# A change to a kernel

A Trainium2 kernel in raw Bass. Each change is traced through the code before it is run; then its result is given, and at the end why.

## The inputs

From the reference program:

~~~python
D_MODEL = 1024
BATCH = 1
SEQ = 256
DEPTH = 2
GRID_W = 64
CTX_LEN = 256
HEAD_DIM = 64
ROPE_BASE = 10000.0
EPS = 1e-6
NEG_INF = -1e30
ATTN_SCALE = HEAD_DIM ** -0.5
Q_BLOCK = 128
CHUNK = 128
A_GROUPS = 4
A_GROUP_DIM = 128
A_WIDTH = A_GROUPS * A_GROUP_DIM
B_HEADS = 4
B_QK_WIDTH = 2 * B_HEADS * HEAD_DIM
B_V_DIM = 2 * HEAD_DIM
B_V_WIDTH = B_HEADS * B_V_DIM
KV_START = 2 * A_WIDTH + B_QK_WIDTH
EVEN_IN = 2 * A_WIDTH + 2 * B_QK_WIDTH + B_V_WIDTH
EVEN_OUT = A_WIDTH + B_V_WIDTH
C_HEADS = 16
C_KV_HEADS = 4
C_GROUP = C_HEADS // C_KV_HEADS
WINDOW = 128
C_Q_WIDTH = C_HEADS * HEAD_DIM
C_KV_WIDTH = C_KV_HEADS * HEAD_DIM
C_IN = C_Q_WIDTH + 2 * C_KV_WIDTH
FFN_HIDDEN = ((8 * D_MODEL + 3 * 256 - 1) // (3 * 256)) * 256
N_EVEN = (DEPTH + 1) // 2
N_ODD = DEPTH // 2
CHUNK_2 = 64
SWA_HEADS = 8
SWA_KV_HEADS = 2
SWA_GROUP = SWA_HEADS // SWA_KV_HEADS
SWA_WINDOW = 128
SWA_WIN_CHUNKS = (SWA_WINDOW + CHUNK_2 - 1) // CHUNK_2
RWKV_HEADS = 4
RWKV_W_RANK = 64
def setup_inputs(seed=0):
    out = dict(first_inputs(seed))
    for name, value in second_inputs(seed + 1).items():
        if name != "x":
            out[name + "_2"] = value
    return out
def setup_inputs(seed=0):
    import zlib
    import numpy as np
    out = dict(_drawn_inputs(seed))
    spreads = {}
    factors = {'norm1_g': 4.962,
     'norm2_g': 4.889,
     'sgu_b': 2.839,
     'diff_lq1': 8.0,
     'diff_lk1': 2.965,
     'diff_lq2': 2.913,
     'diff_subln_g': 6.918,
     'odd_sink': 8.0,
     'swa_sinks_2': 8.0,
     'rwkv_w_up_2': 4.546,
     'rwkv_a0_2': 8.0,
     'rwkv_k_k_2': 6.424,
     'rwkv_k_a_2': 4.824,
     'rwkv_gn_g_2': 5.117,
     'rwkv_gn_b_2': 8.0,
     'gate_bias_2': 4.828,
     'router_b_2': 5.618}
    for name, (base, spread) in spreads.items():
        noise = np.random.default_rng([zlib.crc32(name.encode()), seed]).standard_normal(out[name].shape)
        drawn = base * np.exp(spread * noise) if base else spread * noise
        out[name] = __import__('jax').numpy.asarray(drawn.astype(out[name].dtype))
    for name, factor in factors.items():
        out[name] = (out[name] * factor).astype(out[name].dtype)
    return out
~~~

## The kernel

This version passes the check below. Parts that the changes do not touch are left out, as marked.

~~~python
from contextlib import ExitStack
from itertools import product
import numpy as np
import concourse.bass as bass
from concourse import mybir
F32 = mybir.dt.float32
F32R = mybir.dt.float32r
U32 = mybir.dt.uint32
ALU = mybir.AluOpType
ACT = mybir.ActivationFunctionType
AX_X = mybir.AxisListType.X
P = 128
D = 1024
KD = D // P
T = 256
TC = 256
TT = T + TC
HD = 64
# ... lines 19 to 24 left out
TILES = [(k, rank, 1 if kind is HALF else n, kind) for k, (rank, kinds) in enumerate(ROUNDS) for n, kind in enumerate(kinds)]
# ... lines 26 to 34 left out
CHUNK = 4
RING = 17
SPLIT = 6
AHEAD = 4
BANKS = 6
# ... lines 40 to 46 left out
NARROW = 48
PREP_SLOTS, PREP_STORES = 6, 12
C_SWA, C_RWKV, C_FOX, C_DSA, C_GATE = 0, 768, 1792, 2564, 3272
# ... lines 50 to 56 stand in the diff
        ("sinks", 8), ("mu", 8), ("w0", 2), ("a0", 2), ("kk", 2), ("ka", 2), ("rk", 2), ("gng", 2), ("gnb", 2),
        ("fbias", 1), ("gate_b", 32), ("ln1g", 8), ("ln1b", 8), ("ln2g", 8), ("ln2b", 8), ("wa_up", 256), ("g_up", 256))]
CONST_COLS = [
    ("ident", 128), ("mean_d", 128), ("rows", 8), ("mean_e", 128), ("blk64", 128), ("rot", 128), ("dup0", 128), ("dup1", 128),
# ... lines 61 to 72 left out
X_MORE_AT = PO["sgu_b"][0] + (48 - PO["sgu_b"][0]) % 64
assert X_MORE_AT + (KD - X_LOW_TILES) * T <= PO["sgu_w"][1]
X_LOW_AT = CO["cos"][0] + (48 - CO["cos"][0] - NPAR) % 64
assert CO["cos"][0] <= X_LOW_AT and X_LOW_AT + X_LOW_TILES * T <= CO["band"][1]
FIRST_PAR, FIRST_CON = PO["final_g"][0], CO["mean_e"][0]
def constants():
    c = np.zeros((P, NCON), np.float32)
    def put(name, value):
        a, b = CO[name]
        c[:value.shape[0], a:b] = value.reshape(value.shape[0], -1)
# ... lines 83 to 87 left out
    put("blk64", (i // 64 == j // 64).astype(np.float32))
# ... lines 89 to 164 left out
    assert sum(n for kind, n in order if kind == "gate") == len(PAIRS) * KD
    assert sum(n for kind, n in order if kind == "branch") == len(PAIRS)
# ... lines 167 to 278 left out
def build(nc, stream, experts, params, consts, xin, final_rows, out):
    with ExitStack() as ctx:
        def sb(name, *shape, dt=F32):
            return ctx.enter_context(nc.sbuf_tensor(name, [P, *shape], dt))
        def sem(name):
            return ctx.enter_context(nc.semaphore(name))
# ... lines 285 to 288 left out
        with ExitStack() as weighing:
            weighing.enter_context(nc.sbuf_tensor("under_slots", [P, (RING + 2 * SPLIT) * CHUNK * P], F32))
            YEH = weighing.enter_context(nc.sbuf_tensor("YEH", [P, 2, D], F32R))
            YEL = weighing.enter_context(nc.sbuf_tensor("YEL", [P, 2, D], F32R))
        with ExitStack() as late:
            late.enter_context(nc.sbuf_tensor("under_late", [P, (RING + 2 * SPLIT) * CHUNK * P + KD * TT + NPAR + CO["rot"][0]], F32))
# ... lines 295 to 297 left out
        with ExitStack() as rounding:
            rounding.enter_context(nc.sbuf_tensor("under_rounded", [P, (RING + 2 * SPLIT) * CHUNK * P], F32))
            XR = rounding.enter_context(nc.sbuf_tensor("XR", [P, KD, TT], F32R))
        with ExitStack() as spare:
            spare.enter_context(nc.sbuf_tensor("under_x_low_more", [P, (RING + 2 * SPLIT) * CHUNK * P + KD * TT + X_MORE_AT], F32))
            X_LOW_MORE = spare.enter_context(nc.sbuf_tensor("X_LOW_MORE", [P, KD - X_LOW_TILES, T], F32R))
        with ExitStack() as second:
            second.enter_context(nc.sbuf_tensor("under_x_low", [P, (RING + 2 * SPLIT) * CHUNK * P + KD * TT + NPAR + X_LOW_AT], F32))
# ... lines 306 to 315 left out
        with ExitStack() as feed_forward:
            def ffb(name, *shape, dt=F32):
                return feed_forward.enter_context(nc.sbuf_tensor(name, [P, *shape], dt))
# ... lines 319 to 322 left out
        with ExitStack() as projecting:
            PH = projecting.enter_context(nc.sbuf_tensor("PH", [P, KD, TT], F32R))
            projecting.enter_context(nc.sbuf_tensor("gap0", [P, 4096], F32))
# ... lines 326 to 328 left out
        with ExitStack() as routing:
            def rtb(name, *shape, dt=F32):
                return routing.enter_context(nc.sbuf_tensor(name, [P, *shape], dt))
# ... lines 332 to 345 left out
            WEIGHT, SHARE = rtb("WEIGHT", 4), rtb("SHARE", 2, TOKEN_ROUNDS)
# ... lines 347 to 349 left out
        with ExitStack() as ending:
            ending.enter_context(nc.sbuf_tensor("under_tokens", [P, 2 * KD * TT], F32))
# ... lines 352 to 360 left out
        bank = [ctx.enter_context(nc.psum_tensor(f"bank{i}", [P, 512], F32)) for i in range(8)]
# ... lines 362 to 369 left out
        def pr(name, a=0, b=None):
            lo, hi = PO[name]
            return par[:, lo + a:(hi if b is None else lo + b)]
        def cn(name, a=0, b=None):
            lo, hi = CO[name]
            return con[:, lo + a:(hi if b is None else lo + b)]
# ... lines 376 to 384 left out
        def small(at, n):
            return smalls[:, at:at + n]
# ... lines 387 to 440 left out
        (SHD, LWV, AV, GV, CC, CX, KK, EC, EN, EX) = (view(W0 + 512 * n, 2, T) for n in range(10))
        DELTA = view(W0, KD, T)
        KNORM, RKK, BON = CX, SHD, view(W0 + 5120, 2, T)
# ... lines 444 to 454 left out
        YT = view(W0 + 5632, 2, T)
        YC, YS = view(W0 + 6656, 2, T), view(W0 + 7168, 2, T)
# ... lines 457 to 468 left out
        def pair(p):
# ... lines 470 to 514 left out
        gemm_done, gemm_free = sem("gemm_done"), sem("gemm_free")
# ... lines 516 to 541 left out
        rw_low, rw_asked, rw_given = sem("rw_low"), sem("rw_asked"), sem("rw_given")
# ... lines 543 to 586 left out
        def units_second(l):
# ... lines 588 to 594 left out
            for hp, qt, par in product(range(2), range(2), range(2)):
                h, b, nk = 2 * hp + par, par * HD, (qt + 1) * P
                us.append(unit(FQ[b:b + HD, hp, qt * P:nk], FK[b:b + HD, hp, 0:nk], nk,
                               cn("causal", qt * T, qt * T + nk), None,
                               [FV[:, t, h * HD:(h + 1) * HD] for t in range(qt + 1)],
                               CAT2[:, 6 + hp, qt * P:nk], bias=(h, qt), half=b))
# ... lines 601 to 610 left out
        def turned_in(kind, s, nk):
            if kind == "odd":
                return ET4[:, s % 4, 0:nk]
            slot = ET[:, s // 2 % 2, :]
# ... lines 615 to 620 stand in the diff
            return slice(n * HD, (n + 1) * HD)
        def head_cols(m):
            h = 2 * (m % 2) + m // 4
# ... lines 624 to 626 left out
        def _(sp):
# ... lines 628 to 632 left out
            def gate_fetched(g):
                if g in (0, PREP_ENDS[0], PREP_ENDS[1]):
                    sp.wait_ge(h_hi, PREP_PLACES[(0, PREP_ENDS[0], PREP_ENDS[1]).index(g)][4])
# ... lines 636 to 680 left out
            for p in range(TILE_PAIRS * EXPERTS):
# ... lines 682 to 703 left out
                sp.dma_start(pair(p), experts[bass.ds(which * TILE_PAIRS + r, 1)]).then_inc(piece_moved[p % PAIR_SLOTS], 16)
# ... lines 705 to 711 left out
        def _(pe):
# ... lines 713 to 719 left out
            def read_signal(ins):
                if st["free"]:
                    ins.then_inc(w_read, st["free"])
                    st["free"] = 0
            def mm(o, l, r, start, stop, end=False):
                ins = pe.matmul(o, l, r, start=start, stop=stop)
                if end:
                    ins.then_inc(gemm_done, 1)
# ... lines 728 to 730 left out
            def unit_begin():
                u = st["u"]
                if u >= BANKS:
                    pe.wait_ge(gemm_free, u - BANKS + 1)
# ... lines 735 to 742 left out
            def split_tile(o, hi, lo, k, fresh=False, hidden=False):
# ... lines 744 to 761 left out
                ins.then_inc(gemm_done, 1)
            def split_group(tts, hi, lo, fresh=True):
                units = [unit_begin()[:, 0:tt] for tt in tts]
                for kk in range(KD):
# ... lines 766 to 769 left out
                    for t, (o, tt) in enumerate(zip(units, tts)):
# ... lines 771 to 776 left out
                        if kk == KD - 1:
                            ins.then_inc(gemm_done, 1)
                    st["n"] += CHUNK
                    st["s"] += 1
            def early_group(ni):
                width = T if early_shift(ni) is None else T + 2
                units = [unit_begin()[:, 0:width] for _ in range(GROUP)]
                for kk in range(KD):
# ... lines 785 to 787 left out
                    for t, o in enumerate(units):
# ... lines 789 to 795 left out
                        if kk == KD - 1:
                            ins.then_inc(gemm_done, 1)
# ... lines 798 to 802 left out
            def early_tile(ni, o, width, last):
# ... lines 804 to 820 left out
                ins.then_inc(gemm_done, 1)
# ... lines 822 to 855 left out
            def split_tok_tiles(tiles, n, apart=False):
                hi, lo = (PHN, PLN) if apart else (PH, PL)
                units = [unit_begin()[:, 0:n * P] for _ in range(tiles)]
                for kk in range(KD):
# ... lines 860 to 864 left out
                    for t, o in enumerate(units):
# ... lines 866 to 871 left out
                        if kk == KD - 1:
                            ins.then_inc(gemm_done, 1)
# ... lines 874 to 912 left out
            def dup_unit(lhs, rhs, tt):
                b = unit_begin()
                mm(b[:, 0:tt], lhs, rhs, True, True, True)
# ... lines 916 to 919 left out
            def idle_products(ni, place):
# ... lines 921 to 923 left out
                pe.wait_ge(gemm_free, st["u"] - BANKS + 1)
                for _ in range(IDLE[ni][place]):
                    pe.matmul(b[:, 0:T], ident, cn("chunks", 0, T), start=True, stop=True)
            def route_sums():
                pe.wait_ge(gemm_free, st["u"])
# ... lines 929 to 955 left out
            def attention(us, kind, early, late=None):
                pairs, per = len(us) // 2, 2 if kind == "odd" else 1
                a0, t0, g0 = st["a"], st["t"], st["g"]
                def scores(p):
                    if p >= 2:
                        pe.wait_ge(at_e, a0 + 2 * p - 2)
                    for s in (2 * p, 2 * p + 1):
                        u = us[s]
                        ins = pe.matmul(bank[s % 4][:, 0:u["nk"]], u["q"], u["k"], start=True, stop=u["bias"] is None)
                        if u["bias"] is None:
                            ins.then_inc(at_s, 1)
                    for s in (2 * p, 2 * p + 1):
                        u, b = us[s], bank[s % 4]
                        if u["bias"] is not None:
                            h, qt = u["bias"]
                            pe.matmul(b[:, 0:u["nk"]], sel8[0:4, h, :], FC[0:4, 1, 0:u["nk"]], start=False, stop=False)
                            for kt in range(qt + 1):
                                ins = pe.matmul(b[:, kt * P:(kt + 1) * P], FC[0:4, 0, qt * P:(qt + 1) * P],
                                                sel8[0:4, h, :], start=False, stop=kt == qt)
# ... lines 975 to 982 stand in the diff
                            pe.wait_ge(at_n, a0 + 2 * p)
                            if p >= 2:
                                pe.wait_ge(at_tv, t0 + p - 1)
# ... lines 986 to 1000 left out
                    if p >= 2:
# ... lines 1002 to 1006 left out
                        for kt in range(keys_):
                            for s in shown:
                                u = us[s]
                                b, m = (0, P) if kind == "even" else (u["half"], HD)
                                ins = pe.matmul(pv_bank(kind)[b:b + m, 0:P], u["vals"][kt],
# ... lines 1012 to 1017 stand in the diff
                st["t"] += per * pairs
                st["g"] += pairs
                pe.wait_ge(at_out, st["g"])
# ... lines 1021 to 1348 left out
            for j in range(GROUP, 12):
                projection(TT)
                pe.wait_ge(gemm_free, tile_unit(j - GROUP) + 1)
# ... lines 1352 to 1401 left out
            for j in range(GROUP, 10 + GROUP):
                if j < 10:
                    projection(T)
                pe.wait_ge(gemm_free, u_q + tile_unit(j - GROUP) + 1)
# ... lines 1406 to 1418 left out
            for l in range(2):
# ... lines 1420 to 1445 left out
                pe.wait_ge(gemm_free, st["u"])
# ... lines 1447 to 1464 left out
                for src in (lambda j: KR[:, j, 0, :], lambda j: BH[:, j, :], lambda j: KH[:, j, :], lambda j: RP[:, 4 + j, :]):
# ... lines 1466 to 1469 left out
                    ins.then_inc(gemm_done, 1)
# ... lines 1471 to 1528 left out
                for c in range(4):
# ... lines 1530 to 1554 left out
                    for j, part, half in product(range(2), range(2), range(2)):
                        b0, n, m = half * HD, 2 * half + j, 4 * half + 2 * cp + j
                        o = b[b0:b0 + HD, j * 64:(j + 1) * 64]
                        if part == 0:
                            mm(o, SA[rb:rb + 64, n, :], MM[rb:rb + 64, m, HD:2 * HD], True, False)
                        else:
                            mm(o, TOK[3][rb:rb + 64, cp, head_cols(m)], MM[rb:rb + 64, m, 3 * HD:4 * HD],
# ... lines 1562 to 1568 stand in the diff
                gates(TAIL_GATES[2])
                ready_wait()
                branches(KD)
                mixed(l)
# ... lines 1573 to 1579 left out
        def _(act):
            st = dict(u=0, a=0, t=0, g=0, tmp=0, c=0, h=0, ada=0, p=0, pair=0, early=0)
            def f(o, i, fn, **kw):
                return nc.scalar.activation(o, i, fn, **kw)
            def copy_rows(rows, row):
                act.wait_ge(ada_row, st["ada"] + 1)
                f(row[:, :], rows[:, :], ACT.Copy).then_inc(ada_copied, 1)
                st["ada"] += 1
            def norm(ni, tt, high, bias, eps, begin, limits):
# ... lines 1589 to 1591 left out
                f(small(160, 1), pr("eps6"), ACT.Sqrt)
                for j in range(KD):
                    if layer_norm:
                        act.wait_ge(n_c, KD * (ni - 5) + j + 1)
                    else:
                        high_to(limits[j])
                        act.wait_ge(gemm_free, begin + j + 1)
                    f(SQ[:, j, 0:tt], X[:, j, 0:tt], ACT.Square).then_inc(n_sq, 1)
                norm_root(ni, tt, eps)
                norm_written(ni, tt, high, bias)
            def early_norm(ni, high, bias, eps, begin, limits):
                after = limits[-1]
                f(small(160, 1), pr("eps6"), ACT.Sqrt)
                for j in range(KD):
                    high_to(limits[min(j + 1, KD - 1)])
                    act.wait_ge(gemm_free, begin + j + 1)
# ... lines 1608 to 1612 left out
                    f(EARLY_HI[:, j, 0:T], X[:, j, 0:T], ACT.Copy, scale=early_gain(ni)[:, j:j + 1]).then_inc(early_hi, 1)
# ... lines 1614 to 1624 left out
                for j in range(KD):
# ... lines 1626 to 1628 left out
                    else:
                        act.wait_ge(gemm_done, begin + KD + EARLY_TILES)
                    if bias is None:
                        f(high[:, j, 0:T], X[:, j, 0:T], ACT.Copy).then_inc(n_a, 1)
                    else:
                        f(high[:, j, 0:T], SQ[:, j, 0:T], ACT.Identity, bias=bias(j, 0)).then_inc(n_a, 1)
# ... lines 1635 to 1637 left out
            def norm_root(ni, tt, eps):
                act.wait_ge(n_mm, ni + 1)
                if early_root(ni):
                    f(token_root[:, 0:tt // P], NORM[:, 0:tt // P], ACT.Sqrt, bias=eps).then_inc(n_root, 1)
                    return
                f(RS[:, 0:tt], (NORM if ni else FIRST_NORM)[:, 0:tt], ACT.Sqrt, bias=eps).then_inc(n_root, 1)
# ... lines 1644 to 1656 left out
            def x_written(ni, bias):
                for j in range(KD):
                    act.wait_ge(n_x, KD * ni + j + 1)
                    f(X[:, j, 0:T], SQ[:, j, 0:T], ACT.Identity, bias=bias(j, 0)).then_inc(n_out, 1)
                    if ni == 7:
                        f(token_rows(XEH, j), SQ[:, j, 0:T], ACT.Identity, bias=bias(j, 0)).then_inc(t_xh, 1)
            def attention(us, kind, gates_at=None):
                pairs, per = len(us) // 2, 2 if kind == "odd" else 1
                a0, t0, g0 = st["a"], st["t"], st["g"]
                def turned_copy(s):
# ... lines 1667 to 1676 left out
                    f(o, i, ACT.Copy).then_inc(at_tv, 1)
                for s in range(len(us)):
# ... lines 1679 to 1700 left out
                    if kind == "even":
                        if s == 3:
                            f(PH[:, 0:4, :], CAT0[:, 0:4, :], ACT.Copy).then_inc(a_hi, 1)
# ... lines 1704 to 1729 left out
            def diff_sqrt(n):
                h, cols = diff_part(n)
                act.wait_ge(diff_mean, n + 1)
                f(SQM[:, 4 + h, cols], DIFF(n), ACT.Sqrt, bias=pr("eps6")).then_inc(diff_root, 1)
            def diff_high(n):
                h, cols = diff_part(n)
                act.wait_ge(diff_normed, n + 1)
                f(PH[:, 4 + h, cols], CAT0[:, 4 + h, cols], ACT.Copy).then_inc(a_hi, 1)
            def gates(l, n):
                for p in range(st["p"], st["p"] + n):
# ... lines 1740 to 1744 left out
                    f(gate_slot(p), bank[6 + g % 2][:, 0:T], ACT.Tanh, scale=0.5,
                      bias=pr(f"gate_b_{l}", i * KD + j, i * KD + j + 1)).then_inc(gate_kept, 1)
                st["p"] += n
            def high_to(upto):
                while st["c"] < min(upto, CHUNKS):
# ... lines 1750 to 1753 left out
                    f(WH[:, s % SPLIT, :], ring[:, c % RING, :], ACT.Copy).then_inc(w_hi, 1)
                    for g in preps_of(c):
                        act.wait_ge(piece_moved[g % PREP_SLOTS], 48 * (g // PREP_SLOTS) + 16)
                        f(prep_high(g).bitcast(F32R), prep_low(g), ACT.Copy).then_inc(prep_hi, 1)
# ... lines 1758 to 1765 left out
            def ffn_part(c0, tt, last, between, early):
                u0 = st["u"]
                for q in range(FH):
# ... lines 1769 to 1772 left out
                    if early and q < EARLY_TILES // 2:
                        act.wait_ge(early_gate, st["early"] + q + 1)
                        f(TMP[:, q % 2, 0:T], TMP[:, q % 2, 0:T], ACT.Silu, bias=shifts_of[:, 4 * q:4 * q + 1]).then_inc(act_tmp, 1)
                    else:
                        act.wait_ge(gemm_done, u + 1)
                        if st["h"] + q >= 2:
                            act.wait_ge(h_lo, st["h"] + q - 1)
                        f(TMP[:, q % 2, 0:tt], bank[u % BANKS][:, 0:tt], ACT.Silu).then_inc(act_tmp, 1)
# ... lines 1781 to 1783 left out
                    else:
                        act.wait_ge(gemm_free, u + 2)
                    f((HH if tt == TT else HHN)[:, q, 0:tt], TMP[:, q % 2, 0:tt], ACT.Copy).then_inc(h_hi, 1)
# ... lines 1787 to 1799 left out
            def pairs_to(upto):
                while st["pair"] < upto:
# ... lines 1802 to 1806 left out
                    f(WHE[:, s % PAIR_SPLIT, :], pair(p), ACT.Copy).then_inc(pair_hi, 1)
                    st["pair"] += 1
            def gathered(g, n):
# ... lines 1810 to 1813 left out
                f((XEH if n < 2 * count else XEL)[:, at:at + blocks, 0:count, :],
                  gathered_bank(g, n)[:, :].rearrange("p (a b c) -> p a b c", a=blocks, b=count), ACT.Copy).then_inc(e_xe, 1)
            def hidden_high(k, q):
                w = unit_width(q)
                for i, side, kind in sides(k):
                    if kind is FULL:
                        act.wait_ge(e_turned, unit_count(k, q, i))
                        f(HEH[:, side, 2 * q:2 * q + w // P, :].rearrange("p a b -> p (a b)"), turned_bank(k, q, side)[:, 0:w],
                          ACT.Copy).then_inc(e_hh, 1)
# ... lines 1823 to 1827 left out
            def weighted_high(k, half):
                for i, side, kind in sides(k):
# ... lines 1830 to 1832 left out
                    f(YEH[:, i % 2, half * w:(half + 1) * w], down_bank(half, side)[:, 0:w], ACT.Copy,
                      scale=WEIGHT[:, i % 4:i % 4 + 1]).then_inc(e_yh, 1)
            def tokens_high(n):
                act.wait_ge(x_turned, n + 1)
                f(XTH[:, n // 2, n % 2 * 512:(n % 2 + 1) * 512], bank[n][:, :], ACT.Copy).then_inc(xt_hi, 1)
# ... lines 1838 to 1847 left out
            def token_round(k):
                for r in range(TILE_PAIRS):
# ... lines 1850 to 1854 left out
                    if k == 0 and r == 0:
                        for n in range(4):
                            tokens_high(n)
                            f(token_sum(n // 2, n % 2), by_halves(bank[n][:, :]), ACT.Copy).then_inc(t_begun, 1)
                    if k == 0 and r == 1:
                        act.wait_ge(top_v, 1)
                        f(EE[:, 0:2], EE[:, 0:2], ACT.Exp).then_inc(top_e, 1)
# ... lines 1862 to 1878 left out
            def experts():
# ... lines 1880 to 1885 left out
                for t in range(2):
                    act.wait_ge(z_var, t + 1)
                    f(ROOT[:, t:t + 1], MOMENTS[:, t, 1:2], ACT.Sqrt, bias=pr("eps5_scaled")).then_inc(z_root, 1)
# ... lines 1889 to 1903 left out
            for j in range(4):
                act.wait_ge(gemm_free, tile_unit(8 + j) + 1)
                f(U0[:, j, :], U0[:, j, :], ACT.Gelu)
            high_to(PROJ_START[0] + 36)
            for t in range(4):
                act.wait_ge(gemm_free, 20 + t + 1)
# ... lines 1910 to 1912 left out
            f(VRS, VRS, ACT.Sqrt, bias=pr("eps6")).then_inc(v_root, 1)
            act.wait_ge(lam_sum, 1)
            f(lam[:, 2:4], lam[:, 0:2], ACT.Exp).then_inc(lam_exp, 1)
# ... lines 1916 to 1931 left out
            SINK = lambda h: pr("odd_sink", h, h + 1)
# ... lines 1933 to 1935 left out
            for j in range(KD):
                act.wait_ge(at_out, 16 + 2 * (j + 1))
                f(CH1[:, j, :], CAT1[:, j, :], ACT.Copy).then_inc(a_hi, 1)
# ... lines 1939 to 1943 left out
            for l in range(2):
                high_to(PROJ_START[4 + 2 * l] + IN_CHUNKS)
                act.wait_ge(a_lo, KD * (7 + 3 * l))
                for j in range(KD):
                    f(x_low(j), PLN[:, j, :].bitcast(F32), ACT.Copy)
                    f(x_high(j), PHN[:, j, :].bitcast(F32), ACT.Copy).then_inc(x_highs, 1)
                SINK = lambda h: pr(f"sinks_{l}", h, h + 1)
                act.wait_ge(fox_pre, l + 1)
                f(FC[0:4, 3, :], FC[0:4, 2, :], ACT.Exp).then_inc(fox_e, 1)
                act.wait_ge(fox_e, l + 1)
                f(FC[0:4, 3, :], FC[0:4, 3, :], ACT.Ln, bias=1.0).then_inc(fox_ln, 1)
                st["p"] = 0
                attention(units_second(l)[:STEPS], "second", gates_at=(l, (0, 2, 4, 6, 8)))
# ... lines 1957 to 1978 stand in the diff
                for j in range(KD):
                    act.wait_ge(gate_used, l * len(PAIRS) + len(PAIRS) - KD + j + 1)
                    f(PLN[:, j, 0:T], ACC[:, j, :], ACT.Copy, scale=0.5).then_inc(a_hi, 1)
                st["u"] = UB[l]["merge"] + KD
# ... lines 1983 to 1989 left out
                if l == 0:
                    st["u"] = UB[l]["ffn"]
# ... lines 1992 to 1994 left out
                    experts()
                    return
                early_norm(6, PHN, lambda j, s: pr("ln2b_0", j, j + 1), pr("eps5"), **tail)
# ... lines 1998 to 2004 stand in the diff
                dve.wait_ge(dve_chain, st["chain"])
            def take():
                dve.wait_ge(gemm_done, st["u"] + 1)
                st["u"] += 1
                return bank[(st["u"] - 1) % BANKS]
            def free(ins):
                ins.then_inc(gemm_free, 1)
            def settled_but_last():
                dve.wait_ge(gemm_free, st["u"] - 1)
            def settled():
                dve.wait_ge(gemm_free, st["u"])
            marks = {}
            def mark(semaphore, before=None):
                n, slot = marks.get(semaphore.name, (0, len(marks)))
                if n:
                    dve.wait_ge(semaphore, n if before is None else before)
                marks[semaphore.name] = (n + 1, slot)
# ... lines 2022 to 2027 stand in the diff
            def norm(ni, tt, gain, shift, high, low, gains_of=None, between=None):
                if ni >= 5:
                    dve.wait_ge(n_mean, ni - 4)
# ... lines 2031 to 2033 left out
                if 0 < ni < 5:
                    link(V.reciprocal(token_root[:, 0:tt // P], token_root[:, 0:tt // P]))
                    for t in range(tt // P):
                        V.tensor_scalar(RS[:, t * P:(t + 1) * P], ident, token_root[:, t:t + 1], float(D),
# ... lines 2038 to 2127 left out
            def early_kept(ni, u0, n0, dsts):
                root = RS[:, T:2 * T] if ni < 5 else RS[:, 0:T]
                for n, d in enumerate(dsts, n0):
                    dve.wait_ge(gemm_done, u0 + n + 1)
# ... lines 2132 to 2135 left out
            def early_centred(ni, u0, n0, dsts, finals=None):
                dve.wait_ge(gemm_free, u0 + n0 + len(dsts))
# ... lines 2138 to 2145 left out
            def summed(ni, tt, j, u):
# ... lines 2147 to 2150 left out
                else:
                    dve.wait_ge(gemm_free, u)
# ... lines 2153 to 2184 left out
            def rope(q, j):
                b = take()[:, 0:T]
                dve.wait_ge(gemm_free, st["u"] - 1)
# ... lines 2188 to 2202 left out
            def attention(us, kind):
                diff, pairs = kind == "even", len(us) // 2
# ... lines 2205 to 2258 left out
            def branches(l, n):
                for p in range(st["p"], st["p"] + n):
# ... lines 2261 to 2263 left out
                    if i == 0:
                        free(V.scalar_tensor_tensor(ACC[:, j, :], kept, 1.0, b, ALU.add, ALU.mult))
                        V.memset(small(161 + KD * l + j, 1), 0.0).then_inc(gate_used, 1)
# ... lines 2267 to 2292 left out
            def numbered():
                dve.wait_ge(route_mm, 2)
                V.tensor_scalar(SLOT[:, :], bank[5][:, 0:P], 1.0, None, ALU.add)
                V.tensor_tensor(RB[:, :], bank[5][:, P:P + EXPERTS], pr("router_b"), ALU.add).then_inc(slot_kept, 1)
# ... lines 2297 to 2467 left out
                        V.tensor_scalar(CE[:, half_slot(i, g), :], b[:, 0:T], cn("blk64")[:, g * H:g * H + 1], None, ALU.mult)
# ... lines 2469 to 2545 left out
            def ffn_part(c0, tt, gate, ni, early=None):
# ... lines 2547 to 2551 left out
                for q in range(FH):
# ... lines 2553 to 2561 left out
                    if q >= tiles_early:
                        dve.wait_ge(gemm_done, u + 1)
                    dve.wait_ge(act_tmp, st["tmp"] + q + 1)
# ... lines 2565 to 2577 left out
                for j in range(KD):
                    u = u0 + 2 * FH + j
                    low_to(c0 + down_chunks(j) + AHEAD)
                    dve.wait_ge(gemm_done, u + 1)
                    dve.wait_ge(gemm_free, u - UNITS_FFN + 1)
# ... lines 2583 to 2592 left out
            def ffn(k, count, tt, ni, gate, first=None, early=None):
                dve.wait_ge(gemm_done, st["u"])
# ... lines 2595 to 2613 left out
            def modulation(l, lo, hi):
# ... lines 2615 to 2617 left out
                bias = pr(f"ada_b{l}", lo, hi).unsqueeze(2).broadcast_to([P, hi - lo, 2])
# ... lines 2619 to 2677 left out
            link(V.tensor_scalar(lam[:, 6:7], pr("subln"), 1.0 - LAM_INIT, None, ALU.mult))
# ... lines 2679 to 2708 left out
            link(V.tensor_scalar(nsink[:, 0:16], pr("odd_sink"), -1.0, None, ALU.mult))
# ... lines 2710 to 2739 left out
            for l in range(2):
# ... lines 2741 to 2770 left out
                for qt in range(2):
                    nk = (qt + 1) * P
                    dsc, dwk, dt = DSC[:, 0:nk], DWK[:, 0:nk], DT[:, 0:nk]
                    for h in range(4):
                        b = take()[:, 0:nk]
                        w = DV[:, qt, HD + h:HD + h + 1]
                        if h == 0:
                            ins = V.tensor_scalar(dsc, b, 0.0, w, ALU.max, ALU.mult)
                            free(ins)
                        else:
                            free(V.tensor_scalar(dt, b, 0.0, w, ALU.max, ALU.mult))
                            settled()
# ... lines 2783 to 2797 left out
                V.tensor_tensor(DELTA[:, :, 1:T], RP[:, :, 0:T - 1], RP[:, :, 1:T], ALU.subtract)
                link(V.tensor_scalar(DELTA[:, :, 0:1], RP[:, :, 0:1], -1.0, None, ALU.mult))
                for j in range(KD):
# ... lines 2801 to 2830 stand in the diff
                V.tensor_tensor(EX, CC, LWV, ALU.subtract).then_inc(rw_asked, 1)
                for j in range(2):
# ... lines 2833 to 2841 stand in the diff
                link(V.tensor_tensor(BH, BH, EN, ALU.mult))
                go()
                for j in range(2):
# ... lines 2845 to 2848 left out
                for n in range(4):
                    free(V.tensor_copy(TOK[n][:, :, :].rearrange("p a b -> p (a b)"), take()[:, :]))
                for m in (0, 4, 2, 6):
                    free(V.tensor_tensor(MM[:, m:m + 2, :], take()[:, :].rearrange("p (a b) -> p a b", a=2),
                                         over(cn("pairmask"), 2), ALU.mult))
                for par in range(2):
                    b = take()[:, 0:T].rearrange("p (m c) -> p m c", m=4)
                    free(V.tensor_tensor(XX[:, 4 * par:4 * par + 4, 0:HD], b, over(cn("inv0"), 4), ALU.mult))
                settled()
# ... lines 2858 to 2860 left out
                for lev in range(5):
                    link(V.tensor_tensor(LK, MM[:, :, 0:HD], over(cn("levels", lev * HD, (lev + 1) * HD), 8), ALU.mult))
                    go()
                    if lev == 0:
                        b = take()
                        free(V.tensor_tensor(BON, b[:, :].rearrange("p (a b) -> p a b", a=2), RP[:, 4:6, :], ALU.mult))
                    branches(l, int(2 * lev - 1 < KD) if lev else 2)
                    free(V.tensor_copy(PP[:, :, :].rearrange("p a b -> p (a b)"), take()[:, :]))
                    settled()
# ... lines 2870 to 2878 left out
                    settled()
                go()
                free(V.tensor_copy(MVS[:, :, :].rearrange("p a b -> p (a b)"), take()[:, :]))
                for c in range(2):
                    free(V.tensor_scalar(GTN[:, :, chunk_cols(c)], take()[:, 0:T].rearrange("p (a b) -> p a b", a=4), -1.0, None, ALU.mult))
                settled()
                go()
                free(V.tensor_scalar(U0N[:, :, :].rearrange("p a b -> p (a b)"), take()[:, :], -1.0, None, ALU.mult))
                link(V.memset(STATE[:, 0, :], 0.0))
                settled()
                go()
                for c in range(4):
                    cp, rb = c // 2, (c % 2) * 64
                    for par in range(2):
                        b = take()[rb:rb + 64, 0:P].rearrange("p (a b) -> p a b", a=2)
                        m = 4 * par + 2 * cp
                        free(V.tensor_tensor(SA[rb:rb + 64, 2 * par:2 * par + 2, :], b, U0N[rb:rb + 64, m:m + 2, :], ALU.add))
                    settled()
                    go()
                    b = take()
                    if c < 3:
                        link(V.tensor_tensor(STATE[:, 4, :], STATE[:, c, :], b[:, 0:P], ALU.add))
                        for j in range(2):
                            ins = V.tensor_scalar(STATE[:, c + 1, j * 64:(j + 1) * 64], STATE[:, 4, j * 64:(j + 1) * 64],
                                                  EC[:, j, c * 64 + 63:c * 64 + 64], None, ALU.mult)
                        link(ins)
                    free(V.tensor_copy(small(158, 1), b[:, 0:1]))
                    if c < 3:
                        go()
                    yc = YC[:, :, c * 64:(c + 1) * 64]
                    for part in range(2):
                        b = take()[:, 0:P].rearrange("p (a b) -> p a b", a=2)
                        if part:
# ... lines 2912 to 2931 stand in the diff
                link(ins)
                link(V.tensor_tensor(YC, YC, BON, ALU.add))
                link(V.tensor_tensor(CAT2[:, 4:6, :], YC, GV, ALU.mult))
                go()
                assert st["u"] == UB[l]["merge"], (st["u"], UB)
# ... lines 2937 to 2944 left out
                if l:
                    V.tensor_scalar(BEFORE[:, :], cn("causal", 0, P), NEG / 2, None, ALU.is_lt).then_inc(route_tables, 1)
                    V.memset(ONES[:, :], 1.0).then_inc(route_tables, 1)
                    rw = pr("router_w").rearrange("p (k e) -> p k e", k=KD)
                    for o, by in ((RWG, "ln1g_1"), (RWB, "ln1b_1")):
                        ins = V.tensor_tensor(o[:, :, :], rw, pr(by).unsqueeze(2).broadcast_to([P, KD, EXPERTS]), ALU.mult)
# ... lines 2951 to 2957 left out
                settled()
# ... lines 2959 to 2963 left out
                assert st["u"] == UB[l]["ffn"], (st["u"], UB)
                if l == 0:
                    ffn(4, 2, T, 6, None, first=ALPHA, early=5)
                    settled()
# ... lines 2968 to 2973 left out
def _unit_bases():
    u = 20 + 8 + 4 + KD + 2 * UNITS_FFN
    u += 10 + 4 + 10 + 4 + KD + 2 * UNITS_FFN
# ... lines 2977 to 2983 stand in the diff
        u += KD + KD
        out[l]["ffn"] = u
        u += 2 * UNITS_FFN
# ... lines 2987 to 3003 left out
UB = _unit_bases()
# ... lines 3005 to 3010 left out
GATE_AT = [[PROJ_START[4 + 2 * _l] + IN_CHUNKS + _n for _n, _x in enumerate(mixer_chunks()) if _x[0] == "gate"]
           for _l in range(2)]
BRANCH_AT = [[PROJ_START[4 + 2 * _l] + IN_CHUNKS + _n for _n, _x in enumerate(mixer_chunks()) if _x[0] == "branch"]
# ... lines 3014 to 3018 left out
assert sum(count for _, _, count, _, _ in PREP_PLACES) == len(GATES_OF_ALL)
# ... lines 3020 to 3114 left out
def gather_of(i):
    return next(g for g, (first, count) in enumerate(GATHERS) if first <= i < first + count)
# ... lines 3117 to 3123 left out
def kernel(**inputs):
# ... lines 3125 to 3130 left out
    for n, blk in enumerate(plan):
# ... lines 3132 to 3145 left out
    def put(name, v):
        lo, hi = PO[name]
        par[:, lo:hi] = v
# ... lines 3149 to 3154 stand in the diff
    cv = np.stack([cols(a["c"][0]), cols(a["c_ctx"])], -1)
    put("cvec", cv.reshape(P, -1))
    for l in range(2):
# ... lines 3158 to 3161 left out
    put("sgu_b", a["sgu_b"][0].reshape(1, -1))
    put("lqk", np.concatenate([a[n][0] for n in ("diff_lq1", "diff_lk1", "diff_lq2", "diff_lk2")])[None])
    put("subln", cols(a["diff_subln_g"][0]))
    put("odd_sink", a["odd_sink"][0][None])
    put("sgu_w", a["sgu_w"][0].transpose(2, 0, 1).reshape(P, -1))
    put("router_w", a["router_w_2"][0].reshape(KD, P, 8).transpose(1, 0, 2).reshape(P, -1))
    put("router_b", a["router_b_2"][0][None])
# ... lines 3169 to 3193 left out
~~~

## The check

Each version is built for the chip and then run in the instruction-level simulator with its race detector on. The run must end, and the outputs must be finite and agree with the reference within bounds. A version can fail by a data race, a semaphore race, a deadlock, NaN or inf, wrong values, a read of memory that it has not written, or a refusal by the build. The simulator fills memory that was never written with NaN and refuses most reads of bytes that still belong to an earlier tile.

## Change 1, to the kernel above

~~~diff
--- before.py
+++ after.py
@@ -50,7 +50,7 @@
 PARAM_COLS = [
     ("eps6", 1), ("eps5", 1), ("epsgn", 1), ("cvec", 2 * KD),
     ("ada_b0", 48), ("ada_b1", 48), ("n1g0", KD), ("n1g1", KD), ("n2g0", KD), ("n2g1", KD), ("final_g", KD),
-    ("sgu_b", 512), ("lqk", 256), ("subln", 1), ("odd_sink", 16), ("sgu_w", 512), ("router_w", 64), ("router_b", 8), ("spare", 13), ("eps5_scaled", 1),
+    ("sgu_b", 512), ("lqk", 256), ("subln", 1), ("odd_sink", 16), ("sgu_w", 512), ("router_w", 64), ("router_b", 8), ("eps12", 1), ("spare", 12), ("eps5_scaled", 1),
 ]
 for _l in range(2):
     PARAM_COLS += [(f"{n}_{_l}", w) for n, w in (
@@ -615,6 +615,8 @@
             return slot[:, 0:nk] if kind == "even" else slot[:, s % 2 * T:s % 2 * T + nk]
         def pv_bank(kind):
             return bank[6 if kind == "odd" else 5]
+        def halves_of(b):
+            return b[:, :].rearrange("p (a b) -> p a b", a=2)
         def rows_of(c):
             return slice(c * HD, (c + 1) * HD)
         def chunk_cols(n):
@@ -975,8 +977,6 @@
                             ins.then_inc(at_s, 1)
                 scores(0)
                 for p in range(pairs + 2):
-                    if p + 1 < pairs:
-                        scores(p + 1)
                     early(p)
                     if 1 <= p <= pairs:
                         if kind != "odd":
@@ -1012,6 +1012,8 @@
                                                 turned_in(kind, s, u["nk"])[:, kt * P:(kt + 1) * P],
                                                 start=kt == 0, stop=kt == keys_ - 1)
                         ins.then_inc(at_o, 1)
+                    if p + 1 < pairs:
+                        scores(p + 1)
                     if late is not None:
                         late(p)
                 st["a"] += len(us)
@@ -1562,7 +1564,7 @@
                                False, True, n == 3)
                 gates(TAIL_GATES[0])
                 ready_wait()
-                dup_unit(cn("blk64"), YT[:, :, :].rearrange("p a b -> p (a b)"), 512)
+                dup_unit(cn("blk64"), YC[:, :, :].rearrange("p a b -> p (a b)"), 512)
                 gates(TAIL_GATES[1])
                 ready_wait()
                 dup_unit(cn("blk64"), YS[:, :, :].rearrange("p a b -> p (a b)"), 512)
@@ -1957,22 +1959,32 @@
                 gates(l, 3)
                 attention(units_second(l)[STEPS:], "second", gates_at=(l, (1, 3, 5, 7, 8)))
                 gates(l, 1)
-                act.wait_ge(rw_asked, 5 * l + 1)
+                act.wait_ge(rw_asked, 2 * l + 1)
                 f(LOW[0:64, 0, :], RP[0:64, 6, :], ACT.Tanh)
                 f(LOW[:, 1, :], RP[:, 7, :], ACT.Sigmoid).then_inc(rw_low, 1)
                 gates(l, 2)
-                act.wait_ge(rw_asked, 5 * l + 2)
-                f(KNORM, KNORM, ACT.Sqrt).then_inc(rw_given, 1)
-                act.wait_ge(rw_asked, 5 * l + 3)
-                f(LWV, LWV, ACT.Sigmoid)
-                f(AV, AV, ACT.Sigmoid).then_inc(rw_given, 1)
-                act.wait_ge(rw_asked, 5 * l + 4)
-                f(EC, CC, ACT.Exp)
-                f(EN, CC, ACT.Exp, scale=-1.0)
-                f(EX, EX, ACT.Exp).then_inc(rw_given, 1)
+                u = UB[l]["knorm"]
+                act.wait_ge(gemm_done, u + 1)
+                f(KNORM, halves_of(bank[u % BANKS]), ACT.Sqrt, bias=pr("eps12")).then_inc(rw_given, 1)
+                for n, (o, by) in enumerate(((LWV, f"w0_{l}"), (AV, f"a0_{l}"))):
+                    for j in range(2):
+                        v = u + 1 + 2 * n + j
+                        act.wait_ge(gemm_done, v + 1)
+                        ins = f(o[:, j, :], bank[v % BANKS][:, 0:T], ACT.Sigmoid, bias=pr(by, j, j + 1))
+                ins.then_inc(rw_given, 1)
+                for j in range(2):
+                    act.wait_ge(gemm_done, u + 5 + j + 1)
+                    ins = f(GV[:, j, :], bank[(u + 5 + j) % BANKS][:, 0:T], ACT.Copy)
+                ins.then_inc(rw_given, 1)
+                act.wait_ge(rw_asked, 2 * l + 2)
+                decay = float(np.exp(-0.5))
+                f(EC, CC, ACT.Exp, scale=-decay)
+                f(EN, CC, ACT.Exp, scale=decay)
+                f(EX, EX, ACT.Exp, scale=-decay).then_inc(rw_given, 1)
                 gates(l, 1 + 2 + 2 + 5 + 3)
-                act.wait_ge(rw_asked, 5 * l + 5)
-                f(YS, YS, ACT.Sqrt, bias=pr("epsgn")).then_inc(rw_given, 1)
+                u = UB[l]["merge"] - 1
+                act.wait_ge(gemm_done, u + 1)
+                f(YS, halves_of(bank[u % BANKS]), ACT.Sqrt, bias=pr("epsgn"), scale=1.0 / HD).then_inc(rw_given, 1)
                 gates(l, 2 + 1)
                 st["c"] = PROJ_START[5 + 2 * l]
                 high_to(PROJ_START[5 + 2 * l] + AHEAD)
@@ -1998,7 +2010,7 @@
         @block.vector
         def _(dve):
             V = nc.vector
-            st = dict(u=0, a=0, g=0, tmp=0, chain=0, c=0, h=0, p=0, pair=0)
+            st = dict(u=0, a=0, g=0, tmp=0, chain=0, c=0, h=0, p=0, pair=0, back=0)
             def link(ins):
                 st["chain"] += 1
                 ins.then_inc(dve_chain, 1)
@@ -2022,6 +2034,10 @@
                 V.memset(small(140 + slot, 1), 0.0).then_inc(semaphore, 1)
             def go():
                 mark(ready)
+            def given_back(n):
+                V.memset(small(285 + st["back"], 1), 0.0).then_inc(gemm_free, n)
+                st["u"] += n
+                st["back"] += 1
             def copy_units(dsts, m=P):
                 for d in dsts:
                     free(V.tensor_copy(d, take()[0:d.shape[0], 0:d.shape[1]]))
@@ -2801,30 +2817,18 @@
                     ins = V.scalar_tensor_tensor(RP[:, j, :], DELTA[:, j, :], pr(f"mu_{l}", j, j + 1), RP[:, j, :],
                                                  ALU.mult, ALU.add)
                 link(ins)
-                mark(rw_asked, 5 * l + 0)
+                mark(rw_asked, 2 * l)
                 for j in range(2):
                     ins = V.tensor_scalar(KK[:, j, :], RP[:, 2 + j, :], pr(f"kk_{l}", j, j + 1), None, ALU.mult)
                 link(ins)
                 link(V.tensor_tensor(KNORM, KK, KK, ALU.mult))
                 go()
                 branches(l, 2)
-                b = take()
-                kn = KNORM[:, :, :].rearrange("p a b -> p (a b)")
-                free(V.tensor_scalar(kn, b[:, :], 1e-12, None, ALU.add))
-                settled()
-                mark(rw_asked, 5 * l + 1)
-                for j in range(2):
-                    free(V.tensor_scalar(LWV[:, j, :], take()[:, 0:T], pr(f"w0_{l}", j, j + 1), None, ALU.add))
-                for j in range(2):
-                    free(V.tensor_scalar(AV[:, j, :], take()[:, 0:T], pr(f"a0_{l}", j, j + 1), None, ALU.add))
-                settled()
-                mark(rw_asked, 5 * l + 2)
-                copy_units([GV[:, j, :] for j in range(2)])
-                dve.wait_ge(rw_given, 4 * l + 1)
+                assert st["u"] == UB[l]["knorm"]
+                dve.wait_ge(rw_given, 5 * l + 1)
                 link(V.reciprocal(KNORM, KNORM))
                 link(V.tensor_tensor(KK, KK, KNORM, ALU.mult))
-                dve.wait_ge(rw_given, 4 * l + 2)
-                link(V.tensor_scalar(LWV, LWV, -float(np.exp(-0.5)), None, ALU.mult))
+                dve.wait_ge(rw_given, 5 * l + 2)
                 for j in range(2):
                     ins = V.tensor_tensor_scan(CC[:, j, :], cn("segs"), LWV[:, j, :], 0.0, ALU.mult, ALU.add)
                 link(ins)
@@ -2833,9 +2837,11 @@
                     ins = V.tensor_scalar(BON[:, j, :], AV[:, j, :], -1.0, pr(f"ka_{l}", j, j + 1), ALU.add, ALU.mult)
                 link(ins)
                 link(V.scalar_tensor_tensor(RP[:, 2:4, :], BON, 1.0, RP[:, 2:4, :], ALU.add, ALU.mult))
+                dve.wait_ge(rw_given, 5 * l + 3)
+                given_back(7)
                 branches(l, 2)
                 link(V.tensor_tensor(BH, KK, AV, ALU.mult))
-                dve.wait_ge(rw_given, 4 * l + 3)
+                dve.wait_ge(rw_given, 5 * l + 4)
                 V.tensor_tensor(KR[:, :, 0, :], KK, EX, ALU.mult)
                 V.tensor_tensor(KR[:, :, 1, :], RP[:, 0:2, :], EC, ALU.mult)
                 V.tensor_tensor(KH, RP[:, 2:4, :], EN, ALU.mult)
@@ -2912,20 +2918,16 @@
                             settled_but_last()
                         free(V.tensor_tensor(yc, yc, b, ALU.add) if part else V.tensor_copy(yc, b))
                     settled()
-                link(V.tensor_copy(YT, YC))
                 go()
                 b = take()[:, :].rearrange("p (a b) -> p a b", a=2)
-                link(V.scalar_tensor_tensor(YC, b, -1.0 / HD, YT, ALU.mult, ALU.add))
-                free(V.tensor_tensor(YS, YC, YC, ALU.mult))
+                link(V.scalar_tensor_tensor(YT, b, -1.0 / HD, YC, ALU.mult, ALU.add))
+                free(V.tensor_tensor(YS, YT, YT, ALU.mult))
                 settled()
                 go()
-                b = take()[:, :].rearrange("p (a b) -> p a b", a=2)
-                free(V.tensor_scalar(YS, b, 1.0 / HD, None, ALU.mult))
-                settled()
-                mark(rw_asked, 5 * l + 4)
-                dve.wait_ge(rw_given, 4 * l + 4)
+                dve.wait_ge(rw_given, 5 * l + 5)
                 link(V.reciprocal(YS, YS))
-                link(V.tensor_tensor(YC, YC, YS, ALU.mult))
+                given_back(1)
+                link(V.tensor_tensor(YC, YT, YS, ALU.mult))
                 for j in range(2):
                     ins = V.tensor_scalar(YC[:, j, :], YC[:, j, :], pr(f"gng_{l}", j, j + 1), pr(f"gnb_{l}", j, j + 1),
                                           ALU.mult, ALU.add)
@@ -2977,7 +2979,7 @@
     out = {}
     for l in range(2):
         u += 23 + 6 + 4
-        out[l] = {"index": u}
+        out[l] = {"index": u, "knorm": u + 8 + 10}
         u += 8 + len(PAIRS) - KD
         u += 6 + 2 + 4 + 4 + 2 + 4 * 3 + 2 + 4 + 20 + 2
         out[l]["merge"] = u
@@ -3149,6 +3151,7 @@
     def cols(v):
         return v.reshape(-1, P).T
     put("eps6", 1e-6)
+    put("eps12", 1e-12)
     put("eps5", 1e-5)
     put("epsgn", 64e-5)
     put("eps5_scaled", 1e-5 / ALPHA ** 2)
~~~

### Trace

1. The hunks, in order.
 - `PARAM_COLS`: one column of `spare` becomes `eps12`, so 13 becomes 1 + 12. Last hunk: `put("eps12", 1e-12)`.
 - `halves_of(b)`: a `[P, 2, 256]` view of a PSUM bank.
 - PE `attention`: `scores(p + 1)` moves from the head of trip p to after the value products. Banks 0 to 3; semaphores `at_e`, `at_s`.
 - PE tail: the first `blk64` product reads `YC` instead of `YT`.
 - ACT: reads banks directly for `KNORM`, `LWV`, `AV`, `GV` and `YS`; `rw_asked` goes from 5 to 2 per layer, `rw_given` from 4 to 5; the decay factor moves into the `Exp` scales.
 - DVE: new `given_back(n)`, a memset of `small(285 + back, 1)` with `gemm_free += n`; evacuations of seven units and of one unit are removed.
 - DVE tail: the `YT` copy goes; `YT` now holds the centred value.
 - `_unit_bases`: new key `knorm` = `u + 8 + 10`.

2. `eps12` layout. The sum 1 + 12 equals 13, so `eps5_scaled`, NPAR and all later columns stay in place. `put` fills the column on all partitions, and `pr("eps12")` is a `[P, 1]` fp32 pointer bias, the form already used with `eps6`. The parameter load must precede the read; that DMA is not printed, but the column sits in the same `par` tensor before `spare`. Nothing adverse appears here.

3. `scores` move. Can the later issue starve a wait? Trip 0: `scores(0)` came before the loop, then `early(0)`, then `scores(1)`. Trip 1 waits `at_n >= a0 + 2`, which concerns pair 0, already scored. A middle trip p=3 waits for pair 2, scored at the end of trip 2. `scores(4)` waits `at_e >= a0 + 6`, pairs 0 to 2. With 4 bank slots, pair 4 reuses pair 2's banks, and the wait is the unchanged `pe.wait_ge(at_e, a0 + 2 * p - 2)`. On the last two trips `p + 1 < pairs` is false. Every wait in the trip concerns pair p-1 or older, as far as the lines are printed. Moving the write later adds no hazard.

4. `rw_asked`. Per layer DVE increments it by `mark(rw_asked, 2 * l)` and by the `EX` subtract: two. ACT waits `2*l + 1` and `2*l + 2`. For l=1 the mark first waits `rw_asked >= 2`, which layer 0's `EX` gives. The count agrees.

5. `rw_given`. ACT increments after `KNORM` (1), `AV` (2), `GV` (3), `EX` (4) and `YS` (5). DVE waits `5*l + 1` to `5*l + 5` in that order. This agrees as well.

6. Arithmetic. `LWV` is now the bare sigmoid, `CC` its running sum, and `EX = CC - LWV`. `scale=-decay` on `EC` and `EX` and `+decay` on `EN` give the old exponents. `Sqrt(x + 1e-12)` and `Sqrt(x / 64 + epsgn)` match the old two-step forms. `YT = YC - mean`, `YS = YT*YT`, `YC = YT * YS` keep the result. Values agree.

7. Overlay of `DELTA` (`W0` to `W0 + 2048`) on `SHD, LWV, AV, GV`. May ACT write `LWV` while DVE still reads `DELTA`? `link(ins)` before `mark(rw_asked, 2 * l)` completes those reads, and ACT has passed `rw_asked >= 2*l + 1`. That orders it.

8. Unit numbers. Between `knorm` and the next branch, the removed DVE lines took one unit for `KNORM`, two for `LWV`, two for `AV` and two for `GV`: seven. ACT uses u, u+1 to u+4, u+5 and u+6, also seven. `given_back(7)` advances `st["u"]` by 7, so the builder's `merge` assertion still holds. The bookkeeping in Python is sound.

9. Can the PE issue all seven before any is given back? `BANKS = 6`, and `unit_begin` has `if u >= BANKS: pe.wait_ge(gemm_free, u - BANKS + 1)`. Call the knorm unit K. When the DVE reaches `assert st["u"] == UB[l]["knorm"]`, every earlier unit has been freed once, so `gemm_free` reaches exactly K.
 - Unit K waits for K - 5: met.
 - Unit K+3 waits for K - 2: met.
 - Unit K+5 waits for K: met.
 - Unit K+6 waits for K + 1. Its bank is `(K + 6) % 6`, the knorm bank, so this is the bank-reuse wait.

10. Who raises `gemm_free` to K + 1? In the old code `free(V.tensor_scalar(kn, ...))` released unit K at once, and the `LWV` and `AV` frees followed. All are removed. The DVE now runs `dve.wait_ge(rw_given, 5 * l + 1)`, the reciprocal, `wait_ge(rw_given, 5 * l + 2)`, the scan, `EX`, the `BON` and `RP` lines, then `dve.wait_ge(rw_given, 5 * l + 3)` and only then `given_back(7)`. No `free`, `take` or `branches` lies between. ACT's new block waits on `gemm_done` and, before the `Exp` lines, on `rw_asked`, and increments `rw_given`; it never raises `gemm_free`.

11. Following the circle in layer 0.
 - ACT finishes knorm (`rw_given` 1), the four sigmoids (2) and `GV[:, 0, :]` from unit K+5.
 - For j=1 it waits `gemm_done >= K + 7`, the completion of unit K+6.
 - The PE stands at unit K+6, waiting `gemm_free >= K + 1`.
 - The DVE stands at `rw_given >= 3`, which comes only with the `ins` of `GV` j=1.
 PE waits on DVE, DVE on ACT, ACT on PE. No branch unit can break it: in DVE order the next `branches(l, 2)` follows `given_back`, so any PE branch unit comes after K+6.

12. Does an unseen PE line avoid `unit_begin`? The lines that issue the `w0`, `a0` and `GV` products are left out. The visible `dup_unit` uses `unit_begin`, and reusing the knorm bank needs some wait on its release; in the old code that release was the DVE free. The unit total `6 + 2 + 4 + 4 + ...` also fits 1 + 4 + 2 plus the bonus unit, which supports seven separate units.

13. Remaining places. `given_back(1)` in the tail concerns one unit, fits six banks, and comes after `rw_given 5*l + 5`. The memset columns 285 to 288 depend on the width of `smalls`, which is not printed. ACT reading one bank while the PE writes others is allowed: the Trainium skill's PSUM page places collisions per bank and quadrant. ACT input from PSUM and output to SBUF are legal.

14. Weighing. The orders and counts in steps 2 to 7 close. Steps 9 to 11 give a three-engine circle that does not depend on timing: seven units are held while only six banks exist. It is met in layer 0 of the second half, before any altered value could reach an output. The forecast is a hang there; the one reservation is the unprinted PE lines of step 12.

Verdict before the run: it deadlocks (chance of passing: 5 in 100).

### Result

The version deadlocked.

~~~text
DeadlockException: Deadlock detected!
simulate(): machine quiescent with 14 timeline(s) still parked — deadlock:
  Core 0: PE waits for DVE, DVE waits for ACT, ACT waits for PE.
  Core 0: PE is stuck at I-12719 (Matmult, kernel.py:727): gemm_free (Sem144) is 247 and must be >= 248. DVE I-30662 (Memset, kernel.py:2038) would add 7, but comes 1 instruction after I-30661, where DVE is stuck; 274 more instructions would add to it.
  Core 0: DVE is stuck at I-30661 (EventSemaphore, just before kernel.py:2038): rw_given (Sem204) is 2 and must be >= 3. ACT I-24693 (Activation, kernel.py:1585) would add 1, but ACT is stuck at it; 7 more instructions would add to it.
  Core 0: ACT is stuck at I-24693 (Activation, kernel.py:1585): gemm_done (Sem143) is 253 and must be >= 254. PE I-12719 (Matmult, kernel.py:727) 
~~~

## Trying a fix

Steps 9 to 11 found it. PE's `gemm_free` 247 against 248 is K and K + 1. DVE's `rw_given` 2 against 3 is the `GV` signal. ACT's `gemm_done` 253 against 254 is K + 7. The message is cut after PE's last entry.

~~~diff
--- before.py
+++ after.py
@@ -2011,5 +2011,5 @@
         def _(dve):
             V = nc.vector
-            st = dict(u=0, a=0, g=0, tmp=0, chain=0, c=0, h=0, p=0, pair=0, back=0)
+            st = dict(u=0, a=0, g=0, tmp=0, chain=0, c=0, h=0, p=0, pair=0)
             def link(ins):
                 st["chain"] += 1
@@ -2036,7 +2036,7 @@
                 mark(ready)
             def given_back(n):
-                V.memset(small(285 + st["back"], 1), 0.0).then_inc(gemm_free, n)
+                settled()
+                V.memset(small(285, 1), 0.0).then_inc(gemm_free, n)
                 st["u"] += n
-                st["back"] += 1
             def copy_units(dsts, m=P):
                 for d in dsts:
@@ -2830,4 +2830,5 @@
                 link(V.tensor_tensor(KK, KK, KNORM, ALU.mult))
                 dve.wait_ge(rw_given, 5 * l + 2)
+                given_back(5)
                 for j in range(2):
                     ins = V.tensor_tensor_scan(CC[:, j, :], cn("segs"), LWV[:, j, :], 0.0, ALU.mult, ALU.add)
@@ -2839,5 +2840,5 @@
                 link(V.scalar_tensor_tensor(RP[:, 2:4, :], BON, 1.0, RP[:, 2:4, :], ALU.add, ALU.mult))
                 dve.wait_ge(rw_given, 5 * l + 3)
-                given_back(7)
+                given_back(2)
                 branches(l, 2)
                 link(V.tensor_tensor(BH, KK, AV, ALU.mult))
~~~

After `rw_given` 2, ACT has read units K to K + 4, so five returns let PE issue K + 6; the two `GV` units return after their copies. The total stays seven. A third return per layer would need more columns of `smalls`, whose width is not printed. One column is therefore reused, ordered by `settled()`, which is met because all earlier units are free at each call. A fault in the untested tail or in layer 1 remains possible. Chance of passing: 85 in 100.

The patched version passed the check.

The run confirms that two returns, of five and two units, end the deadlock, and that the rest of the change passes the check; the patched version was not run on a chip. The patch cures the fault and keeps ACT's direct reads of the banks. It gives up the single return of seven and a `small` column per return: `settled()` now orders the reuse of column 285. No run tested that hunk alone.

## Why change 1 failed

The rule stands in the code: `unit_begin` lets unit u start only at `gemm_free >= u - BANKS + 1`, so a release must not wait for a unit that needs that same release. Before the change, DVE freed the knorm unit itself with `free(V.tensor_scalar(kn, ...))` and went on freeing the next six one by one. A chip would likely hang too (not run): the Trainium skill's page on hangs lists unsatisfiable semaphore waits as a cause.

The trace in hindsight. Steps 9 to 11 decided it, and they hold. Step 3 slips in one detail: trip `p` ends with `scores(p + 1)`, so pair 2 is scored at the end of trip 1, not of trip 2; its conclusion stands, since the score comes earlier still. Step 12 rested on left-out PE lines; the message settles the part that matters, since a PE product waits on `gemm_free`. Step 13 left the width of `smalls` open; the patched version writes only column 285 in `given_back`, so its pass does not settle columns 286 to 288.

To carry over. When the frees of rotating PSUM units are batched, for example because evacuation moves to another engine, count the units issued before the first release against the number of rotating banks, and check whether the release waits, directly or through other engines, on a unit that itself needs that release to start.
